# Respacing of the modulation-unit slabs in the early stages, and clock-keeping matmuls after the start phase on the tensor engine

A Trainium2 kernel in raw Bass, reviewed for correctness before it was run.

## The reference

~~~python
import jax, jax.numpy as jnp
from jax import lax
import numpy as np
D_MODEL = 2048
BATCH = 1
SEQ = 256
DEPTH = 2
CTX_LEN = 256
GRID_W = 64
HEAD_DIM = 128
N_HEADS = (D_MODEL // 2) // HEAD_DIM
N_KV_HEADS = N_HEADS // 4
GQA_GROUP = N_HEADS // N_KV_HEADS
Q_WIDTH = N_HEADS * HEAD_DIM
KV_WIDTH = N_KV_HEADS * HEAD_DIM
N_FOURIER_GROUPS = 4
FOURIER_WIDTH = D_MODEL // 2
FOURIER_GROUP_DIM = FOURIER_WIDTH // N_FOURIER_GROUPS
EVEN_IN_WIDTH = FOURIER_WIDTH + Q_WIDTH + 2 * KV_WIDTH
EVEN_MIX_WIDTH = FOURIER_WIDTH + Q_WIDTH
WINDOW = 128
BLOCK = 128
ATTN_SCALE = HEAD_DIM ** -0.5
ROPE_THETA = 10000.0
ROPE_AXIS_DIM = HEAD_DIM // 2
CONV_WIDTH = 3
CONV_DIM = D_MODEL
D_FF = 4 * D_MODEL
N_MOD = 6
NORM_EPS = 1e-6
NEG_INF = -1e30
kernel_name = "hybrid_fourier_swa_shortconv_dit"
def rmsnorm(t, gain):
    tf = t.astype(jnp.float32)
    tf = tf * lax.rsqrt(jnp.mean(tf * tf, axis=-1, keepdims=True) + NORM_EPS)
    return tf.astype(t.dtype) * gain
def modulate(t, gain, shift, scale):
    return rmsnorm(t, gain) * (1 + scale) + shift
def axial_rope_tables(n_tok):
    rows = n_tok // GRID_W
    row = jnp.repeat(jnp.arange(rows, dtype=jnp.float32), GRID_W)
    col = jnp.tile(jnp.arange(GRID_W, dtype=jnp.float32), rows)
    inv_freq = ROPE_THETA ** (-jnp.arange(0, ROPE_AXIS_DIM, 2, dtype=jnp.float32) / ROPE_AXIS_DIM)
    ang = jnp.stack([row[:, None] * inv_freq, col[:, None] * inv_freq], axis=1)
    return jnp.cos(ang), jnp.sin(ang)
def apply_axial_rope(t, cos, sin):
    b, n, h, _ = t.shape
    tf = t.astype(jnp.float32).reshape(b, n, h, 2, 2, ROPE_AXIS_DIM // 2)
    t1, t2 = tf[..., 0, :], tf[..., 1, :]
    cs, sn = cos[None, :, None], sin[None, :, None]
    out = jnp.stack([t1 * cs - t2 * sn, t2 * cs + t1 * sn], axis=-2)
    return out.reshape(b, n, h, HEAD_DIM).astype(t.dtype)
def to_heads(t, n_heads):
    return t.reshape(t.shape[0], t.shape[1], n_heads, HEAD_DIM)
def fourier_mix(u):
    b, n, _ = u.shape
    ug = u.astype(jnp.float32).reshape(b, n, N_FOURIER_GROUPS, FOURIER_GROUP_DIM)
    y = jnp.fft.fft2(ug, axes=(1, 3)).real * (n * FOURIER_GROUP_DIM) ** -0.5
    return y.reshape(b, n, FOURIER_WIDTH).astype(u.dtype)
def sink_logits(sink):
    return sink.astype(jnp.float32).reshape(N_KV_HEADS, GQA_GROUP, 1, 1)
def sink_softmax(scores, sink_l):
    m = sink_l
    for s in scores:
        m = jnp.maximum(m, s.max(axis=-1, keepdims=True))
    exps = [jnp.exp(s - m) for s in scores]
    den = jnp.exp(sink_l - m)
    for e in exps:
        den = den + e.sum(axis=-1, keepdims=True)
    return [e / den for e in exps]
def band_blocks(t):
    b, n = t.shape[:2]
    tb = t.reshape(b, n // BLOCK, BLOCK, N_KV_HEADS, HEAD_DIM)
    tp = jnp.pad(tb, ((0, 0), (1, 1), (0, 0), (0, 0), (0, 0)))
    return jnp.concatenate([tp[:, :-2], tp[:, 1:-1], tp[:, 2:]], axis=2)
def window_attention(q, k, v, k_ctx, v_ctx, sink):
    b, n = q.shape[:2]
    nb = n // BLOCK
    qb = q.reshape(b, nb, BLOCK, N_KV_HEADS, GQA_GROUP, HEAD_DIM)
    kb, vb = band_blocks(k), band_blocks(v)
    s_loc = jnp.einsum('bnqkgd,bnskd->bnkgqs', qb, kb, preferred_element_type=jnp.float32) * ATTN_SCALE
    s_ctx = jnp.einsum('bnqkgd,bckd->bnkgqc', qb, k_ctx, preferred_element_type=jnp.float32) * ATTN_SCALE
    qi = jnp.arange(BLOCK)[:, None]
    kj = jnp.arange(3 * BLOCK)[None, :]
    kpos = (jnp.arange(nb)[:, None, None] - 1) * BLOCK + kj
    valid = (jnp.abs(kj - BLOCK - qi) <= WINDOW) & (kpos >= 0) & (kpos < n)
    s_loc = jnp.where(valid[None, :, None, None], s_loc, NEG_INF)
    p_loc, p_ctx = sink_softmax([s_loc, s_ctx], sink_logits(sink))
    o = (jnp.einsum('bnkgqs,bnskd->bnqkgd', p_loc.astype(v.dtype), vb)
         + jnp.einsum('bnkgqc,bckd->bnqkgd', p_ctx.astype(v.dtype), v_ctx))
    return o.reshape(b, n, Q_WIDTH)
def context_attention(q_c, k_c, v_c, sink):
    b, m = q_c.shape[:2]
    qg = q_c.reshape(b, m, N_KV_HEADS, GQA_GROUP, HEAD_DIM)
    s = jnp.einsum('bqkgd,bckd->bkgqc', qg, k_c, preferred_element_type=jnp.float32) * ATTN_SCALE
    (p,) = sink_softmax([s], sink_logits(sink))
    o = jnp.einsum('bkgqc,bckd->bqkgd', p.astype(v_c.dtype), v_c)
    return o.reshape(b, m, Q_WIDTH)
def split_even(p):
    return jnp.split(p, [FOURIER_WIDTH, FOURIER_WIDTH + Q_WIDTH, FOURIER_WIDTH + Q_WIDTH + KV_WIDTH], axis=-1)
def short_conv_mix(u, w_in, conv_w, w_out):
    gb, gc, xv = jnp.split(u @ w_in, 3, axis=-1)
    z = gc * xv
    zp = jnp.pad(z, ((0, 0), (1, 1), (0, 0)))
    y = conv_w[0] * zp[:, :-2] + conv_w[1] * zp[:, 1:-1] + conv_w[2] * zp[:, 2:]
    return (gb * y) @ w_out
def sq_relu_mlp(u, w1, w2):
    return jnp.square(jax.nn.relu(u @ w1)) @ w2
def setup_inputs(seed: int = 0) -> dict:
    key = jax.random.key(seed)
    ks = jax.random.split(key, 16)
    n_att = (DEPTH + 1) // 2
    n_conv = DEPTH // 2
    def nrm(k, shape, fan_in):
        return jax.random.normal(k, shape, jnp.float32) * fan_in ** -0.5
    return {
        "x": jax.random.normal(ks[0], (BATCH, SEQ, D_MODEL), jnp.float32),
        "c": jax.random.normal(ks[1], (BATCH, D_MODEL), jnp.float32),
        "ctx": jax.random.normal(ks[2], (BATCH, CTX_LEN, D_MODEL), jnp.float32),
        "c_ctx": jax.random.normal(ks[3], (D_MODEL,), jnp.float32),
        "w_mod": nrm(ks[4], (DEPTH, D_MODEL, N_MOD * D_MODEL), D_MODEL),
        "b_mod": 0.01 * jax.random.normal(ks[5], (DEPTH, N_MOD * D_MODEL), jnp.float32),
        "norm_gains": 1.0 + 0.01 * jax.random.normal(ks[6], (DEPTH, 4, D_MODEL), jnp.float32),
        "att_w_in": nrm(ks[7], (n_att, D_MODEL, EVEN_IN_WIDTH), D_MODEL),
        "att_sink": jax.random.normal(ks[8], (n_att, N_HEADS), jnp.float32),
        "att_w_out": nrm(ks[9], (n_att, EVEN_MIX_WIDTH, D_MODEL), EVEN_MIX_WIDTH),
        "conv_w_in": nrm(ks[10], (n_conv, D_MODEL, 3 * CONV_DIM), D_MODEL),
        "conv_w": nrm(ks[11], (n_conv, CONV_WIDTH, CONV_DIM), CONV_WIDTH),
        "conv_w_out": nrm(ks[12], (n_conv, CONV_DIM, D_MODEL), CONV_DIM),
        "mlp_w1": nrm(ks[13], (DEPTH, D_MODEL, D_FF), D_MODEL),
        "mlp_w2": nrm(ks[14], (DEPTH, D_FF, D_MODEL), D_FF),
    }
def reference(x, c, ctx, c_ctx, w_mod, b_mod, norm_gains, att_w_in, att_sink, att_w_out,
              conv_w_in, conv_w, conv_w_out, mlp_w1, mlp_w2):
    n_tok = x.shape[1]
    cos, sin = axial_rope_tables(n_tok)
    silu_c = jax.nn.silu(c)
    silu_cc = jax.nn.silu(c_ctx)
    h_ctx = ctx
    for l in range(DEPTH):
        g = norm_gains[l]
        is_attn = l % 2 == 0
        ctx_update = any(j % 2 == 0 for j in range(l + 1, DEPTH))
        sh_m, sc_m, gt_m, sh_f, sc_f, gt_f = [t[:, None] for t in
                                              jnp.split(silu_c @ w_mod[l] + b_mod[l], N_MOD, axis=-1)]
        if is_attn or ctx_update:
            csh_m, csc_m, cgt_m, csh_f, csc_f, cgt_f = jnp.split(silu_cc @ w_mod[l] + b_mod[l], N_MOD, axis=-1)
        ux = modulate(x, g[0], sh_m, sc_m)
        if is_attn:
            a = l // 2
            w_in, w_out, sink = att_w_in[a], att_w_out[a], att_sink[a]
            uc = modulate(h_ctx, g[0], csh_m, csc_m)
            if ctx_update:
                f_c, q_c, k_c, v_c = split_even(uc @ w_in)
            else:
                k_c, v_c = jnp.split(uc @ w_in[:, FOURIER_WIDTH + Q_WIDTH:], 2, axis=-1)
            k_c, v_c = to_heads(k_c, N_KV_HEADS), to_heads(v_c, N_KV_HEADS)
            f_x, q_x, k_x, v_x = split_even(ux @ w_in)
            q_x = apply_axial_rope(to_heads(q_x, N_HEADS), cos, sin)
            k_x = apply_axial_rope(to_heads(k_x, N_KV_HEADS), cos, sin)
            v_x = to_heads(v_x, N_KV_HEADS)
            attn_x = window_attention(q_x, k_x, v_x, k_c, v_c, sink)
            mix_x = jnp.concatenate([fourier_mix(f_x), attn_x], axis=-1) @ w_out
            if ctx_update:
                attn_c = context_attention(to_heads(q_c, N_HEADS), k_c, v_c, sink)
                mix_c = jnp.concatenate([fourier_mix(f_c), attn_c], axis=-1) @ w_out
        else:
            m = l // 2
            mix_x = short_conv_mix(ux, conv_w_in[m], conv_w[m], conv_w_out[m])
            if ctx_update:
                mix_c = short_conv_mix(modulate(h_ctx, g[0], csh_m, csc_m), conv_w_in[m], conv_w[m], conv_w_out[m])
        x = x + gt_m * rmsnorm(mix_x, g[1])
        x = x + gt_f * rmsnorm(sq_relu_mlp(modulate(x, g[2], sh_f, sc_f), mlp_w1[l], mlp_w2[l]), g[3])
        if ctx_update:
            h_ctx = h_ctx + cgt_m * rmsnorm(mix_c, g[1])
            h_ctx = h_ctx + cgt_f * rmsnorm(sq_relu_mlp(modulate(h_ctx, g[2], csh_f, csc_f), mlp_w1[l], mlp_w2[l]), g[3])
    return x
_drawn_inputs = setup_inputs
def setup_inputs(seed=0):
    import zlib
    import numpy as np
    out = dict(_drawn_inputs(seed))
    spreads = {}
    factors = {'b_mod': 2.704, 'norm_gains': 3.884, 'att_sink': 8.0}
    for name, (base, spread) in spreads.items():
        noise = np.random.default_rng([zlib.crc32(name.encode()), seed]).standard_normal(out[name].shape)
        drawn = base * np.exp(spread * noise) if base else spread * noise
        out[name] = __import__('jax').numpy.asarray(drawn.astype(out[name].dtype))
    for name, factor in factors.items():
        out[name] = (out[name] * factor).astype(out[name].dtype)
    return out
~~~

## The kernel before

This version passed the check below.

Parts that the change does not touch are left out, as marked.

~~~python
from contextlib import ExitStack
import concourse.bass as bass
from concourse import mybir
F32 = mybir.dt.float32
F32R = mybir.dt.float32r
ALU = mybir.AluOpType
ACT = mybir.ActivationFunctionType
AX_X = mybir.AxisListType.X
RADD = bass.bass_isa.ReduceOp.add
P = 128
D = 2048
T = 256
KC = D // P
GW = 512
SLOTS = 4
CPS = 2
SL = KC // CPS
HEADS, KV_HEADS, HD = 8, 2, 128
GQA = HEADS // KV_HEADS
FG = 4
D_FF = 4 * D
SCALE = float(HD) ** -0.5
EPS_COL, SEL_COL, TAB_FIRST, TAB_W = 256, 258, 260, 2052
HALF = D // 2
UNIT = KC
START_SLABS = 4 * KC
START_F = 3 * KC
EARLY = 8
START_SLOTS = SLOTS + EARLY
PG_Q, PG_KV, PG_F, PG_WO = 0, 2, 3, 5
ATT_COLS = (1024, 1536, 2048, 0, 512)
PG_MLP = (9, 57)
PG_CONV, PG_CO = 41, 53
W_KV, W_F = 2 * SL, 3 * SL
def slab_of(pg):
    return SL * pg
UNITS = [(0, 4, 0), (0, 4, 1), (0, 3, 0), (0, 2, 0), (0, 2, 1), (0, 3, 1), (0, 5, 0),
         (1, 0, 0), (1, 0, 1), (1, 1, 0), (1, 1, 1), (1, 2, 0), (0, 5, 1), (1, 2, 1),
         (1, 3, 0), (1, 3, 1), (1, 4, 0), (1, 4, 1), (1, 5, 0), (1, 5, 1)]
MIX_UNITS = (2, 3)
LATE_UNIT, LATE_SLOTS = 4, 3
ACT_PAIRS = (1, 3, 5)
DVE_FIRST = 2
POOL_FIRST = 5
COLUMN_UNITS = (5, 17)
GATES = (3, 4, 6, 11, 12, 13, 18, 19)
U_WO, U_MLP0, U_CO, U_MLP1 = 5, 6, 17, 18
PAIRS = KC // 2
UNIT_AT = ((0,), (1,), (), (), (), (2,), (3,), ())
UNIT_EARLY = ((0, ((0,), (1,), (), (2,), (), (3,), (4,), ())), (5, ((0,), (1,), (), (2,), (), (3,), (4,), ())),
              (10, ((0,), (1,), (2,), (), (3,), (4,), (5,), ())), (16, ()))
def sums_before(pg):
    return 2 * pg - 1
def by_tokens(pg):
    return PG_F <= pg < PG_WO + 4 or PG_CO <= pg < PG_CO + 4 or any(
        pg0 <= pg < pg0 + 32 and (pg - pg0) % 8 >= 4 for pg0 in PG_MLP)
def copies_before(pg):
    return 2 * sum(1 for g in range(pg) if g != PG_KV and not by_tokens(g))
def halves_before(pg):
    return pg - (pg > PG_KV)
def pooled_before(un):
    if isinstance(un, int):
        return un - POOL_FIRST - sum(1 for c in COLUMN_UNITS if c < un)
    return un - (POOL_FIRST + 1)
def masks_before(un):
    return pooled_before(un) - sum(1 for g in GATES if POOL_FIRST <= g < un)
def first_slab(un):
    return (un - 3) * UNIT
def unit_col(u):
    l, v, h = UNITS[u]
    return l * 6 * KC + v * KC + h * (KC // 2)
def backbone_program(nc, x_in, c_in, ctx_in, c_ctx, w_mod, b_mod, gains, att_w_in, sink, att_w_out,
                     conv_w_in, conv_w, conv_w_out, mlp_w1, mlp_w2, tables, out):
    with ExitStack() as ctx:
        def sb(name, shape, dt=F32):
            return ctx.enter_context(nc.sbuf_tensor(name, shape, dt))
        def sem(name):
            return ctx.enter_context(nc.semaphore(name))
        x = sb("x", [P, 2, D])
        u = sb("u", [P, KC, 2 * T], F32R)
        with nc.sbuf_tensor("early", [P, EARLY, 1024], F32) as early:
            pass
        h = sb("h", [P, KC, 2 * T], F32R)
        y = sb("y", [P, KC, T])
        fq = sb("fq", [P, KC, T])
        raw = sb("raw", [P, SLOTS, 1024])
        whi = sb("whi", [P, SLOTS, 1024], F32R)
        wlo = sb("wlo", [P, SLOTS, 1024], F32R)
        mraw = sb("mraw", [P, 2, HALF])
        acc = sb("acc", [P, 2, HALF])
        red = sb("red", [P, HALF])
        kv = sb("kv", [P, D])
        tab = sb("tab", [P, TAB_W])
        tmp = [sb(f"tmp{i}", [P, 2, T]) for i in range(2)]
        diag = sb("diag", [P, 4, P])
        st = sb("st", [P, 64])
        junk = sb("junk", [P, GW])
        small = sb("small", [P, 400])
        vt = sb("vt", [P, 12 * KC])
        modc = sb("modc", [P, 2, 2 * KC])
        cs = sb("cs", [P, 2 * KC])
        sg = sb("sg", [P, 2 * KC])
        der = sb("der", [P, KC])
        t8 = sb("t8", [P, KC // 2])
        nsink = sb("nsink", [P, 2, HEADS])
        sinkr = sb("sinkr", [1, HEADS])
        sm = sb("sm", [P, 5, 2 * HEADS])
        ps = ctx.enter_context(nc.psum_tensor("ps", [P, 8, 512], F32))
        ident, ones = tab[:, 0:128], tab[:, 128:256]
        cosT, sinT = tab[:, 260:516], tab[:, 516:772]
        masks = (tab[:, 772:900], tab[:, 900:1028])
        dft = tab[:, 1028:2052].rearrange("p (k n) -> p k n", k=2)
        eps, sel = tab[:, EPS_COL:EPS_COL + 1], tab[:, SEL_COL:SEL_COL + 2]
        crs = junk[:, :].rearrange("p (k m) -> p k m", k=KC)
        cT, gT = small[:, 0:32], small[:, 32:160]
        bT, cwT = small[:, 160:352], small[:, 352:400]
        kT = kv[:, 0:1024].rearrange("p (k t) -> p k t", k=KV_HEADS)
        v = kv[:, 1024:2048].rearrange("p (k d) -> p k d", k=4)
        yf = y[:, :, :].rearrange("p c t -> p (c t)")
        ff = fq[:, :, :].rearrange("p c t -> p (c t)")
        qs = [y[:, 4 * i:4 * i + 2, :] for i in range(2)]
        qsw = [y[:, 4 * i + 2:4 * i + 4, :] for i in range(2)]
        fin = yf[:, 2048:4096].rearrange("p (a n) -> p a n", a=2)
        qh = fq[:, 0:8, :]
        prob = [yf[:, 512 * i:512 * i + 512] for i in range(2)]
        probT = [ff[:, 2048 + 1024 * i:3072 + 1024 * i].rearrange("p (k q) -> p k q", k=4) for i in range(2)]
        row = (red[:, :], acc[:, 1, :])
        mix_row = (red[:, :], ff[:, 0:HALF])
        late_sum = early[:, LATE_SLOTS, :]
        first_row = diag[:, 2, :]
        yt = yf.rearrange("p (a d) -> p a d", a=2)
        ucs = (tuple(yf[:, 1024 + GW * m:1024 + GW * (m + 1)] for m in range(2)),
               tuple(tmp[m][:, :, :].rearrange("p c t -> p (c t)") for m in range(2)))
        whole = [tmp[a][:, :, :].rearrange("p c t -> p (c t)") for a in range(2)]
        gate = (kv[:, :], ff[:, 0:D], kv[:, :], ff[:, 0:D])
        bias_row = tab[:, 1028:2052]
        sqj = [ff[:, 2048 + GW * i:2048 + GW * (i + 1)] for i in range(4)]
        mt = [fq[:, 8 + 2 * i:10 + 2 * i, :] for i in range(2)]
# ... lines 139 to 197 left out
        def right(slot, half):
            return ps[:, 4 * slot + 2 * half:4 * slot + 2 * half + 2, T:2 * T]
        def two_tiles(bank):
            return ps[:, bank, :].rearrange("p (c t) -> p c t", c=2)
        def row_of(pg, a):
            return ps[:, 4 * (pg % 2) + a, :]
# ... lines 204 to 209 left out
        def _(sp):
            def rows(t):
                return t.rearrange("(c p) -> c p", p=P)
            stage = acc[:, 0, :]
            sp.dma_start(tab[:, 0:TAB_FIRST], tables[:, 0:TAB_FIRST]).then_inc(tab_landed, 16)
            sp.dma_start(stage[0:16, 0:128], rows(c_in.rearrange("a d -> (a d)"))).then_inc(small_landed, 16)
            sp.dma_start(stage[16:32, 0:128], rows(c_ctx)).then_inc(small_landed, 16)
# ... lines 217 to 244 left out
            def stage_loads(w0, wt, row0, col0, un, n_m, l, mcol, ahead, early=False, gate_un=None):
                for i in range(4):
                    source = ahead if i == 3 else out_slab((i + 1) * GW) if wt is None else group_slabs(
                        wt, row0, col0 + (i + 1) * GW)
                    k0, at = UNIT_EARLY[i] if early else (4 * i, UNIT_AT)
                    load_step(w0 + SL * (i + 1), source, first_slab(un) + k0, k0, l, mcol, at if n_m else ())
                    if gate_un is not None and i == 0:
# ... lines 252 to 293 left out
            for w in range(SLOTS, SL):
                att_slab(w)
            sp.dma_start(tab[:, TAB_FIRST:TAB_W], tables[:, TAB_FIRST:TAB_W]).then_inc(tab_landed, 16)
            first_unit_slab(0)
            first_unit_slab(1)
# ... lines 299 to 324 left out
            gate_rows(3)
            stage_loads(slab_of(PG_WO), None, 0, 0, U_WO, 4, 0, mcol(U_WO), group_slabs(mlp_w1[0], 0, 0), True,
                        gate_un=4)
            def mlp_loads(l, u0, loop_units, ahead):
# ... lines 329 to 332 left out
                                gate_un=gate1)
                    stage_loads(w0 + q * 64 + 32, w2, q * D, 0, un + 1, n_m, ml[1], mc2, nxt, early, gate2)
                if l == 0:
                    quarter(0, u0, 4, (0, 1), 5 * D, 0, group_slabs(w1, 0, D))
                else:
                    quarter(0, u0, 4, (1, 1), 5 * D, 5 * D + HALF, group_slabs(w1, 0, D))
                with sp.Fori(1, 3) as q:
                    quarter(q, q * 2 + u0, loop_units, (1, 1), q * D - HALF, q * D,
                            group_slabs(w1, 0, q * D + D))
                quarter(3, u0 + 6, loop_units, (0, 1), 5 * D + HALF, 2 * D + HALF, ahead, True,
                        (11, 19)[l], (12, None)[l])
            ci, co = conv_w_in[0], conv_w_out[0]
            gate_rows(6)
            mlp_loads(0, U_MLP0, 4, group_slabs(ci, 0, D))
            gate_rows(13)
            for t in range(4):
                for j in range(3):
                    wt, col0 = ((ci, 2 * D + t * GW), (ci, t * GW), (ci, D + (t + 1) * GW) if t < 3 else (co, 0))[j]
                    un, k0 = conv_unit(3 * t + j)
                    load_step(slab_of(PG_CONV + 3 * t + j + 1), group_slabs(wt, 0, col0), first_slab(un) + k0, k0, 1,
                              mcol(un))
            stage_loads(slab_of(PG_CO), co, 0, 0, U_CO, 4, 1, mcol(U_CO), group_slabs(mlp_w1[1], 0, 0), True)
            gate_rows(18)
            mlp_loads(1, U_MLP1, 0, None)
            for a in range(2):
                for b in range(4):
                    sp.wait_ge(x_step, 24 + 4 * a + b + 1)
                    sp.dma_start(out[0, a * P:(a + 1) * P, b * 512:(b + 1) * 512],
                                 x[:, a, b * 512:(b + 1) * 512]).then_inc(out_stored, 16)
            sp.wait_ge(out_stored, 16 * 8)
        @block.tensor
        def _(pe):
            stage = acc[:, 0, :]
            pe.wait_ge(tab_landed, 16)
            pe.wait_ge(small_landed, 7 * 16)
            for n, col, dst in ((32, 0, 0), (128, 128, 32), (96, 256, 160), (96, 384, 256), (48, 512, 352)):
                last = pe.transpose(ps[:, 3, dst:dst + n], stage[0:n, col:col + 128], ident[0:n, 0:n])
            last.then_inc(small_t, 1)
            pe.matmul(ps[:, 2, 0:HEADS], ones[0:1, :], sinkr[:, :], start=True, stop=True).then_inc(sink_b, 1)
            def turn_pair(src, d0, b, bank, turned):
                for c in range(2):
                    for a in range(2):
                        k = 2 * b + c
                        last = pe.matmul(ps[:, bank, c * T + a * P:c * T + (a + 1) * P], src[:, a, k * P:(k + 1) * P],
                                         diag[:, d0 + a, :], start=True, stop=True)
                last.then_inc(turned, 1)
            def turn_rows(hv):
                pe.wait_ge(row_copied, hv + 1)
                if hv == 3:
                    pe.wait_ge(modc_step, 1)
                for c in range(8):
                    last = pe.matmul(ps[:, 5 if hv == 2 else 4, hv * 16 + 2 * c:hv * 16 + 2 * c + 2], row[hv % 2][:, c * P:(c + 1) * P],
                                     sel, start=True, stop=True)
                last.then_inc(row_t, 1)
            def beside_slab(w):
                if 0 <= w - PE_TURN_CTX < 8:
                    i = w - PE_TURN_CTX
                    if i == 0:
                        pe.wait_ge(diag_ready, 1)
                    if i >= 2:
                        pe.wait_ge(ctx_copied, i - 1)
                    turn_pair(yt, 2, i, 6 + i % 2, ctx_t)
                if 0 <= w - PE_TURN_X < 8:
                    i = w - PE_TURN_X
                    if i == 0:
                        pe.wait_ge(diag_ready, 2)
                        pe.wait_ge(ctx_copied, 8)
                    if i >= 2:
                        pe.wait_ge(x_copied, i - 1)
                    turn_pair(x, 0, i, 6 + i % 2, x_t)
                if w % KC == PE_TURN_ROWS and w > KC:
                    turn_rows(w // KC - 1)
            def group_slab(pg, slot, src, s):
                for half in range(2):
                    for c in range(CPS):
                        k = s * CPS + c
                        for m in (2 * half, 2 * half + 1):
                            cols = slice(c * GW + m * P, c * GW + (m + 1) * P)
                            bank = ps[:, 4 * slot + m, :]
                            pe.matmul(bank, whi[:, s % SLOTS, cols], src[:, k, :], start=(k == 0), stop=False)
                            last = pe.matmul(bank[:, 0:T], wlo[:, s % SLOTS, cols], src[:, k, 0:T], start=False,
                                             stop=(k == KC - 1))
                    if s == SL - 1 and half == 0:
                        last.then_inc(half_done, 1)
                last.then_inc(slab_used, 1)
            def first_group_slab(s):
                pe.wait_ge(lo_ready, s + 1)
                pe.wait_ge(u_ready, s + 1)
                group_slab(PG_Q, 0, u, s)
            pe.wait_ge(crs_ready, 1)
            for w in range(START_SLABS):
                hv, k = divmod(w, KC)
                beside_slab(w)
                if k == 0 and hv == 1:
                    pe.wait_ge(small_copied, 1)
                    pe.wait_ge(sink_copied, 1)
                if k == 0 and hv == 2:
                    pe.wait_ge(row_copied, 1)
                if k == 0 and hv == 3:
                    pe.wait_ge(x_copied, 8)
                pe.wait_ge(start_landed[start_slot(w)], 16 * start_rounds(w))
                for n in range(2):
                    tile = 32 * ((k + 2 * n) % 4)
                    last = pe.matmul(ps[tile:tile + 32, (0, 2, 0, 6)[hv] + n, :], crs[:, k, :],
                                     start_slab(w)[:, n * 512:(n + 1) * 512], start=(k < 4), stop=(k >= KC - 4),
                                     tile_position=(0, tile))
                last.then_inc(start_used, 1)
                if w in PE_FIRST:
                    first_group_slab(PE_FIRST.index(w))
            turn_rows(3)
            for s in range(SLOTS, SL):
                first_group_slab(s)
            def group(pg, slot, src, slab_waits=None, ahead=None):
                w0 = slab_of(pg)
                for s in range(SL):
                    if ahead is not None:
                        ahead(s)
                    pe.wait_ge(lo_ready, w0 + (s + 1))
                    if slab_waits is not None:
                        slab_waits(s)
                    group_slab(pg, slot, src, s)
            def token_group(pg, slot, src, slab_waits, closing=False, order=tuple(range(SL)), src2=None):
                w0 = slab_of(pg)
                def products(s, a):
                    for c in range(CPS):
                        k = order[s] * CPS + c
                        left_src = src2 if src2 is not None and k >= KC // 2 else src
                        high = left_src[:, k, a * P:(a + 1) * P]
                        low = left_src[:, k, T + a * P:T + (a + 1) * P]
                        cols = slice(c * GW, (c + 1) * GW)
                        o = ps[:, 4 * slot + a, :]
                        first, final = s == 0 and c == 0, s == SL - 1 and c == CPS - 1
                        pe.matmul(o, high, whi[:, s % SLOTS, cols], start=first, stop=False)
                        pe.matmul(o, high, wlo[:, s % SLOTS, cols], start=False, stop=False)
                        last = pe.matmul(o, low, whi[:, s % SLOTS, cols], start=False, stop=final)
                    return last
                def slab_waits_all(s):
                    pe.wait_ge(lo_ready, w0 + (s + 1))
                    if slab_waits is not None:
                        slab_waits(s)
                for s in range(SL - SLOTS if closing else SL):
                    slab_waits_all(s)
                    for a in range(2):
                        last = products(s, a)
                        if s == SL - 1 and a == 0:
                            last.then_inc(half_done, 1)
                    last.then_inc(slab_used, 1)
                if closing:
                    for s in range(SL - SLOTS, SL):
                        slab_waits_all(s)
                        last = products(s, 0)
                    last.then_inc(half_done, 1)
                    for s in range(SL - SLOTS, SL):
                        products(s, 1).then_inc(slab_used, 1)
            def group_kv():
                for s in range(SL):
                    pe.wait_ge(lo_ready, W_KV + s + 1)
                    pe.wait_ge(c_ready, s // 2 + 1)
                    for c in range(CPS):
                        k = s * CPS + c
                        for i, src in enumerate((u, h)):
                            for m in range(2):
                                cols = slice(c * GW + m * P, c * GW + (m + 1) * P)
                                o = ps[:, i, m * T:(m + 1) * T]
                                pe.matmul(o, whi[:, s % SLOTS, cols], src[:, k, 0:T], start=(k == 0 and m == 0),
                                          stop=False)
                                pe.matmul(o, whi[:, s % SLOTS, cols], src[:, k, T:2 * T], start=False, stop=False)
                                pe.matmul(o, wlo[:, s % SLOTS, cols], src[:, k, 0:T], start=False,
                                          stop=(k == KC - 1 and m == 1))
                            for a in range(2):
                                cols = slice(c * GW + 2 * P, (c + 1) * GW)
                                o = ps[:, 2 + i, a * T:(a + 1) * T]
                                high = src[:, k, a * P:(a + 1) * P]
                                low = src[:, k, T + a * P:T + (a + 1) * P]
                                pe.matmul(o, high, whi[:, s % SLOTS, cols], start=(k == 0 and a == 0), stop=False)
                                pe.matmul(o, high, wlo[:, s % SLOTS, cols], start=False, stop=False)
                                last = pe.matmul(o, low, whi[:, s % SLOTS, cols], start=False,
                                                 stop=(k == KC - 1 and a == 1))
                    last.then_inc(slab_used, 1)
            def as_u_comes(base):
                return lambda s: pe.wait_ge(u_ready, base + s + 1)
            group(PG_Q + 1, 1, u)
            pe.wait_ge(sum_done, 2)
            pe.wait_ge(modc_step, 4)
            group_kv()
            pe.wait_ge(sum_done, 4)
            pe.wait_ge(tab_landed, 32)
            def fourier_slab(i):
                w = W_F + i
                pe.wait_ge(lo_ready, w + 1)
                if i == SL:
                    pe.wait_ge(sum_done, sums_before(PG_F) + 2)
                for a in range(2):
                    o = ps[:, 4 + a, :]
                    for c in range(CPS):
                        k = i % SL * CPS + c
# ... lines 529 to 548 left out
            def scores(un):
# ... lines 550 to 555 left out
                pe.matmul(ps[:, un % 2, :], qh[:, hd, qt * P:(qt + 1) * P], kT[:, hd // GQA, :],
                          start=True, stop=True).then_inc(s_done, 1)
            def turn_probs(un):
                pe.wait_ge(pn_ready, un + 1)
# ... lines 560 to 563 left out
                for kt in range(4):
                    last = pe.transpose(ps[:, 2, kt * P:(kt + 1) * P], prob[un % 2][:, kt * P:(kt + 1) * P],
                                        ident)
                last.then_inc(pt_done, 1)
            def values(hd):
# ... lines 569 to 575 left out
                last.then_inc(pv_done, 1)
            def token_dft(g):
                pe.wait_ge(sum_done, sums_before(PG_F) + 2 * (g // 2 + 1))
                if g == 0:
                    pe.wait_ge(sum_done, sums_before(PG_F) + 4)
                else:
                    pe.wait_ge(fa_copied, 4 * g)
                for m in range(2):
                    for a in range(2):
                        last = pe.matmul(ps[:, 4 + m, :], fin[:, a, g * T + m * P:g * T + (m + 1) * P], dft[:, a, :],
                                         start=(a == 0), stop=(a == 1))
                    last.then_inc(fa_done, 1)
            def channel_dft(g):
                pe.wait_ge(fa_copied, 4 * g + 4)
                if g < 2:
                    pe.wait_ge(p_ready, 2 * HEADS - 1 + g)
                else:
                    pe.wait_ge(f_ready, g - 1)
                for m in range(2):
                    for i in range(4):
                        trig, kc = divmod(i, 2)
                        last = pe.matmul(ps[:, g % 2, m * T:(m + 1) * T],
                                         dft[:, kc, trig * T + m * P:trig * T + (m + 1) * P],
                                         ucs[g % 2][kc][:, trig * T:(trig + 1) * T], start=(i == 0), stop=(i == 3))
                last.then_inc(fb_done, 1)
            def unit_columns(un):
                src, pick = ((acc[:, 0, :], ones[:, 0:2]), (acc[:, 1, :], ones[:, 0:2]), (mix_row[0], sel))[un]
                for c in range(KC // 2):
                    last = pe.matmul(ps[:, 6, 16 * un + 2 * c:16 * un + 2 * c + 2], src[:, c * P:(c + 1) * P],
                                     pick, start=True, stop=True)
                if un == 2:
                    last.then_inc(columns_done, 1)
            for t in range(24):
                if t < 2 * SL:
                    fourier_slab(t)
                else:
                    stage_dft, g = DFT_ORDER[t - 2 * SL]
                    (channel_dft if stage_dft else token_dft)(g)
                if 0 <= t - 4 < 2 * HEADS:
                    turn_probs(t - 4)
                if 0 <= t - 2 < 2 * HEADS:
                    scores(t - 2)
                if t >= 7 and t % 2 and t // 2 - 3 < HEADS:
                    values(t // 2 - 3)
                for n in mix_slabs(t):
                    mix_slab(n)
                if t == 21:
                    pe.wait_ge(mix_copied, 2)
                    pe.wait_ge(m_used, UNIT)
                if t == 22:
                    pe.wait_ge(m_used, DVE_FIRST * UNIT)
                if t >= 21:
                    unit_columns(t - 21)
            def spread_gate(i, bank):
                pick, rows = ((first_row, mix_row[1]), (ones, late_sum))[i]
                for n in range(2):
                    last = pe.matmul(ps[:, bank + n, :], pick, rows[:, n * 512:(n + 1) * 512], start=True, stop=True)
                last.then_inc(gate_spread, 1)
            def sum_columns(un):
                pe.wait_ge(m_used, first_slab(un) + UNIT)
                pe.wait_ge(mod_ready, un)
                for c in range(KC // 2):
                    last = pe.matmul(ps[:, 6, 2 * c:2 * c + 2], acc[:, un % 2, c * P:(c + 1) * P], ones[:, 0:2],
                                     start=True, stop=True)
                last.then_inc(columns_done, 1)
            def out_waits(s):
                if s == 0:
                    pe.wait_ge(o_ready, HEADS)
                if s == 1:
                    pe.wait_ge(pt_copied, 2 * HEADS)
                    pe.wait_ge(first_row_ready, 1)
                    pe.wait_ge(mix_copied, 2)
                    spread_gate(0, 2)
                if s >= SL // 2:
                    pe.wait_ge(f_ready, s - SL // 2 + 1)
                if s == SL // 2 + 1:
                    pe.wait_ge(mod_ready, 3)
                    pe.wait_ge(late_used, UNIT)
                    spread_gate(1, 6)
            for i in range(4):
                if i >= 2:
                    pe.wait_ge(sum_done, sums_before(PG_WO + i - 1))
                token_group(PG_WO + i, (PG_WO + i) % 2, u,
                            (out_waits, None, None, lambda s: sum_columns(U_WO) if s == 4 else None)[i], closing=(i == 3),
                            order=OUT_ORDER, src2=h)
            def keep_clock(bank, n):
                for _ in range(n):
                    pe.matmul(ps[:, bank, :], ident, tab[:, 0:512], start=True, stop=True)
            def turns(j, slot):
                def turn_half(b, a):
                    for c in range(2):
                        k = 2 * b + c
                        last = pe.transpose(ps[:, turn_bank(slot, b), c * T + a * P:c * T + (a + 1) * P],
                                            yt[:, a, k * P:(k + 1) * P], ident)
                    if a:
                        last.then_inc(u_t, 1)
                def turn(b):
                    if b % 2 == 0:
                        pe.wait_ge(x_scaled, 6 * j + b)
                    if b in (5, 7):
                        pe.wait_ge(act_shifted, 3 * j + (b - 3) // 2)
                    elif b >= 4:
                        pe.wait_ge(u_shifted, shifts_through(j, b - 4))
                    turn_half(b, 0)
                    turn_half(b, 1)
                def ahead(s):
                    if s == 0:
                        pe.wait_ge(first_scaled, 3 * j + 1)
                        turn_half(0, 0)
                        turn_half(1, 0)
                        keep_clock(4 * (1 - slot) + 3, 4)
                        for b in range(2):
                            pe.wait_ge(first_scaled, 3 * j + 2 + b)
                            turn_half(b, 1)
                        keep_clock(4 * (1 - slot) + 3, 2)
                    elif s == 1:
                        turn(2)
                        turn(3)
                    elif s < SL - 2:
                        turn(s + 2)
                return ahead
            def mlp_groups(l):
                pg0, n0 = PG_MLP[l], 32 * l
                def quarter(q, opened=False):
                    for i in range(4):
                        if not (opened and i == 0):
                            pe.wait_ge(sum_done, q * 16 + sums_before(pg0 + i - 1))
                        start = opened and i == 0
                        group(q * 8 + (pg0 + i), (pg0 + i) % 2, u, as_u_comes((8, 24)[l]) if start else None,
                              turns(2 * l, (pg0 + 1) % 2) if start else None)
                    for i in range(4):
                        pe.wait_ge(sum_done, q * 16 + sums_before(pg0 + 4 + i - 1))
                        token_group(q * 8 + (pg0 + 4 + i), (pg0 + i) % 2, h, lambda s: pe.wait_ge(h_ready, q * 8 + (n0 + s + 1)),
                                    closing=(i == 3 and isinstance(q, int) and q == 3))
                quarter(0, opened=True)
                with pe.Fori(1, 3) as q:
                    quarter(q)
                quarter(3)
            mlp_groups(0)
            for i in range(12):
                if i:
                    pe.wait_ge(sum_done, sums_before(PG_CONV + i - 1))
                group(PG_CONV + i, (PG_CONV + i) % 2, u, None if i else as_u_comes(16),
                      None if i else turns(1, (PG_CONV + 1) % 2))
            for i in range(4):
                pe.wait_ge(sum_done, sums_before(PG_CO + i - 1))
                def slab_waits(s):
                    pe.wait_ge(conv_ready, s + 1)
                    if i == 3 and s == 4:
                        sum_columns(U_CO)
                token_group(PG_CO + i, (PG_CO + i) % 2, h, slab_waits, closing=(i == 3))
            mlp_groups(1)
        @block.scalar
        def _(act):
            def hi(w, s):
                act.wait_ge(w_landed[s], w * 4 + (16 - 4 * s))
                if not (isinstance(w, int) and w < SLOTS):
                    act.wait_ge(slab_used, w - (SLOTS - 1))
                act.activation(whi[:, s, :], raw[:, s, :], ACT.Copy).then_inc(hi_ready, 1)
            def step(w, evict=None, after=None, closing=False):
                for s in range(2 if closing else SL):
                    if s == 3 and evict:
                        evict()
                    hi(w + s, s % SLOTS)
                    if s == 3 and after:
                        after()
                if closing:
                    if evict:
                        evict()
                    if after:
                        after()
            act.wait_ge(small_copied, 1)
            act.activation(sg[:, :], cT, ACT.Exp, scale=-1.0).then_inc(silu_exp, 1)
# ... lines 749 to 755 left out
            def copy_row(hv):
# ... lines 757 to 759 left out
                if hv >= 2:
                    act.wait_ge(row_t, hv - 1)
                bank = (0, 2, 0, 6)[hv]
                act.activation(row[hv % 2].rearrange("p (m n) -> p m n", m=2), ps[:, bank:bank + 2, :],
                               ACT.Copy).then_inc(row_copied, 1)
            act.wait_ge(ctx_landed, 16)
# ... lines 766 to 1032 left out
        def _(dve):
# ... lines 1034 to 1082 left out
            def stage_units(un, n_m, i, parity, early=False):
                k0, at = UNIT_EARLY[i] if early else (4 * i, UNIT_AT)
                def f(s):
                    if n_m and s < len(at):
# ... lines 1087 to 1090 left out
            def finish_unit(un, col, masks=None):
                dve.wait_ge(unit_summed, pooled_before(un) + 1)
                dve.wait_ge(mod_ready, un)
                blocks = red[:, :].rearrange("p (c f) -> p c f", f=P)
                dve.tensor_tensor(blocks, blocks, ident.unsqueeze(1).broadcast_to([P, KC // 2, P]),
                                  ALU.mult).then_inc(unit_masked, 1)
                dve.wait_ge(unit_masked, (masks_before(un) if masks is None else masks) + 1)
# ... lines 1098 to 1148 left out
            def diagonals(d0, r):
                dve.tensor_scalar(diag[:, d0, :], ident, r[:, 0:1], None, ALU.mult)
                dve.tensor_scalar(diag[:, d0 + 1, :], ident, r[:, 1:2], None, ALU.mult).then_inc(diag_ready, 1)
            def both(a):
                return a.unsqueeze(2).broadcast_to([P, KC, 2])
# ... lines 1154 to 1390 left out
            def out_units(un):
                return lambda i: stage_units(un, 4, i, un % 2, True)
            last_stage(0, PG_WO, out_units(U_WO), slab_of(PG_MLP[0]), False, ((3,), (4,), (), (5,)))
            def boundary(j, scale, gain, shift, w0):
# ... lines 1395 to 1428 left out
            def mlp(l, u0, loop_units):
# ... lines 1430 to 1477 left out
                w1_steps(0, u0, 4)
                w2_steps(0, u0 + 1, 4, True)
                finish(u0)
                with dve.Fori(1, 3) as q:
# ... lines 1482 to 1490 left out
                def closing_units(i):
                    return stage_units(u0 + 7, loop_units, i, 1, True)
                last_stage(1 + 2 * l, pg0 + 28, closing_units, slab_of(PG_CONV) if l == 0 else None, True,
                           ((), (u0 + 6,)) if loop_units else ())
            boundary(0, 4 * KC, 2 * KC, 3 * KC, slab_of(PG_MLP[0]))
# ... lines 1496 to 1584 left out
OUT_ORDER = tuple((s + SL // 2) % SL for s in range(SL))
DFT_ORDER = ((0, 0), (0, 1), (1, 0), (0, 2), (1, 1), (0, 3), (1, 2), (1, 3))
MIX_COPIES = (10, 18)
LATE_AT = {18: (0, 1), 19: (2, 3), 20: (4, 5), 21: (6, 7, 8), 22: (9, 10, 11), 23: (12, 13, 14), 24: (15,)}
FIRST_SLABS = (((), (), (), (), (0,), (), (), (1,)), ((2,), (3,), (4,), (5,), (6,), (), (), (7,)))
FIRST_LOADS = {16: (2,), 19: (3,), 20: (4,), 21: (5,), 22: (6,), 23: (7,), 24: (8,), 27: (9,), 28: (10,), 29: (11,),
# ... lines 1591 to 1593 left out
LOAD_CTX, LOAD_X = 3, 5
PE_TURN_CTX, PE_TURN_X, PE_TURN_ROWS = 8, 20, 1
PE_FIRST = (54, 56, 58, 60)
def conv_unit(i):
    return 14 + i // 4, 4 * (i % 4)
MOD_NEEDED = (6, 11, 18)
# ... lines 1600 to 1624 left out
_INS = ["x", "c", "ctx", "c_ctx", "w_mod", "b_mod", "norm_gains", "att_w_in", "att_sink", "att_w_out", "conv_w_in",
        "conv_w", "conv_w_out", "mlp_w1", "mlp_w2"]
def kernel(**inputs):
# ... lines 1628 to 1634 left out
    args = [nc.dram_tensor(n, a.shape, _mybir.dt.from_np(a.dtype), kind="ExternalInput").ap()
            for n, a in arrays.items()]
    args.append(nc.dram_tensor("out_0_dram", (1, T, D), F32, kind="ExternalOutput").ap())
# ... lines 1638 to 1641 left out
~~~

## The change

The early stages now spread a modulation unit's sixteen slabs as six, six and four over the first three groups, instead of five, five and six, so the unit's sum is ready sooner in the third group. `keep_clock` moves up in the tensor program, and four of its discarded matmuls run between `turn_rows(3)` and the rest of the first query group. They keep the PE array busy while slabs 4 to 7 arrive, so the query group does not start at the throttled clock that the Trainium skill describes in "TensorE: Matmul & The Clock Gate".

~~~diff
--- before.py
+++ after.py
@@ -46,10 +46,10 @@
 GATES = (3, 4, 6, 11, 12, 13, 18, 19)
 U_WO, U_MLP0, U_CO, U_MLP1 = 5, 6, 17, 18
 PAIRS = KC // 2
 UNIT_AT = ((0,), (1,), (), (), (), (2,), (3,), ())
-UNIT_EARLY = ((0, ((0,), (1,), (), (2,), (), (3,), (4,), ())), (5, ((0,), (1,), (), (2,), (), (3,), (4,), ())),
-              (10, ((0,), (1,), (2,), (), (3,), (4,), (5,), ())), (16, ()))
+UNIT_EARLY = ((0, ((0,), (1,), (), (2,), (3,), (4,), (5,), ())), (6, ((0,), (1,), (), (2,), (3,), (4,), (5,), ())),
+              (12, ((0,), (1,), (2,), (3,), (), (), (), ())), (16, ()))
 def sums_before(pg):
     return 2 * pg - 1
 def by_tokens(pg):
     return PG_F <= pg < PG_WO + 4 or PG_CO <= pg < PG_CO + 4 or any(
@@ -414,8 +414,11 @@
                                              stop=(k == KC - 1))
                     if s == SL - 1 and half == 0:
                         last.then_inc(half_done, 1)
                 last.then_inc(slab_used, 1)
+            def keep_clock(bank, n):
+                for _ in range(n):
+                    pe.matmul(ps[:, bank, :], ident, tab[:, 0:512], start=True, stop=True)
             def first_group_slab(s):
                 pe.wait_ge(lo_ready, s + 1)
                 pe.wait_ge(u_ready, s + 1)
                 group_slab(PG_Q, 0, u, s)
@@ -439,8 +442,9 @@
                 last.then_inc(start_used, 1)
                 if w in PE_FIRST:
                     first_group_slab(PE_FIRST.index(w))
             turn_rows(3)
+            keep_clock(7, 4)
             for s in range(SLOTS, SL):
                 first_group_slab(s)
             def group(pg, slot, src, slab_waits=None, ahead=None):
                 w0 = slab_of(pg)
@@ -657,11 +661,8 @@
                     pe.wait_ge(sum_done, sums_before(PG_WO + i - 1))
                 token_group(PG_WO + i, (PG_WO + i) % 2, u,
                             (out_waits, None, None, lambda s: sum_columns(U_WO) if s == 4 else None)[i], closing=(i == 3),
                             order=OUT_ORDER, src2=h)
-            def keep_clock(bank, n):
-                for _ in range(n):
-                    pe.matmul(ps[:, bank, :], ident, tab[:, 0:512], start=True, stop=True)
             def turns(j, slot):
                 def turn_half(b, a):
                     for c in range(2):
                         k = 2 * b + c
~~~

## The check

The check is the build for the chip, then a run in the instruction-level simulator with its race detector on. The run must end, and the outputs must be finite and agree with the reference within bounds. The ways it can end:

A. it passes
B. a data race: two accesses to the same memory (SBUF, PSUM or DRAM) that nothing orders, a PSUM bank conflict among them
C. a semaphore race: a wait that different increments can meet, or an increment or clear that is not ordered with a wait and can change what the wait sees
D. deadlock or hang: instructions wait on each other for ever, whether the build finds the cycle, the simulator stops, or the run times out
E. NaN or inf turns up in an output or on the way
F. wrong values: finite, but they differ from the reference by more than the check allows
G. a read of memory that was never written or still holds another tile's data, or an access out of bounds
H. the build refuses the kernel: no space, an operand or instruction that the hardware rules do not allow, or a check of the builder such as low-precision accumulation
I. the chip stops the program with an error

## The review, before the run

**New `keep_clock(7, 4)`: its SBUF operands.** Each call is `pe.matmul(ps[:, bank, :], ident, tab[:, 0:512], ...)`. The stationary operand is `tab[:, 0:128]`, and the moving operand is `tab` columns 0 to 511.

`tab` is loaded by two DMAs. The first, `tab[:, 0:TAB_FIRST]` with `TAB_FIRST` = 260, is issued at the top of the sync program. The second, `tab[:, TAB_FIRST:TAB_W]`, is issued only after `for w in range(SLOTS, SL): att_slab(w)`. Columns 260 to 511 of the new read therefore belong to the second DMA.

Each DMA adds 16 to `tab_landed`. Up to the new call, the tensor engine has executed only `pe.wait_ge(tab_landed, 16)`. Its wait for the second load, `pe.wait_ge(tab_landed, 32)`, stands after `group_kv()`.

The other waits before the call are `small_landed`, `crs_ready`, `diag_ready`, `small_copied`, `sink_copied`, `start_landed`, `row_copied`, `modc_step` 1, `lo_ready` and `u_ready` up to 4, and the ctx/x copy counts. In the code shown, none of them is a consequence of the second load. An indirect order through `modc_step` would need the vector engine to wait for the full table first. That is unlikely, because the modulation columns need only `ident`, `ones` and `sel`, all below column 260.

**Timing.** `PE_FIRST` ends at 60, where PE waits for `lo_ready` 4. Raw slots for slabs 4 to 7 come free at about that time, so the sync queue can issue those four loads of 512 KiB and then the table load of about 900 KiB. PE reaches the call after start slab 63 and one row copy, roughly 2 µs later. At about 360 GB/s the four slabs alone take near 6 µs and the table 2.5 µs more. The read most likely falls while the table DMA is issued and not landed. Even if it landed in time, nothing would order the two.

The results go to bank 7 and are discarded, so final values would not show the fault. Columns not yet written would also hold NaN, which makes a NaN or unwritten-read report a rival. The old uses, inside `turns`, run long after the wait for 32.

**PSUM bank 7.** Start half 3 writes banks 6 and 7, and the scalar engine copies them in `copy_row(3)`. `turn_rows(3)` waits for `row_copied` 4 first, so that read is finished. The x turns through banks 6 and 7 are closed by `x_copied` 8 at `hv == 3`. `first_group_slab` uses slot 0, banks 0 to 3. Group `PG_Q + 1` later opens bank 7 with `start=(k == 0)` on the same engine, which overwrites the leftovers. Safe.

**Shape and rules.** 512 fp32 columns fill one bank exactly, with `start=True, stop=True`, and the operand dtypes match the old calls. `keep_clock` is now defined before both uses and is still visible to `turns`. Safe.

**`UNIT_EARLY`.** The bases are 0, 6, 12, 16 and the lists hold 6, 6, 4 and 0 entries, so slabs 0 to 15 each occur once and in order. Both `stage_loads` and `stage_units` read the same tuple, so load and consume positions agree, and a unit's `m_used` total stays 16. Safe.

**Ring of two `mraw` slots.** The densest run is four consecutive steps with one slab each. The old third list already ran three in a row at both ends. A load should wait only for a slab consumed two entries earlier, and the weight slabs for those steps were queued before it, so no cycle appears. `sum_columns(U_WO)` still waits for the full unit in group 3. Probably safe, though `load_step` is not shown.

**Numerics.** The accumulation order over `k` is unchanged and the bank 7 products are unused.

Least trust: `tab[:, 0:512]` read at `keep_clock(7, 4)`, 252 columns of it covered only by the later wait for 32.

A 5%, B 73%, C 1%, D 3%, E 7%, F 1%, G 9%, H 1%, I 0%

Forecast: B

## The result

The version failed with a data race.

~~~text
RaceCondition: Single-core race (core 0)
READ(tab) without proper synchronization with prior op WRITE(tab) that updates tab_landed to 32, but this READ only waited on tab_landed >= 16. The prior op is SDMA packets on HWDGE queue of SP (qSPDynamicHW) engines 0,1,2,3,4,5,6,7,8,9,10,11,12,13,14,15 (#82 on engine 0).
Prior Instruction I-194 :  SP DMACopy out=[dt.float32@tab_set+260:[[2052, 128], [1, 1792]]] in=[dt.float32@tables_dram_set+260:[[2052, 128], [1, 1792]]] queue=qSPDynamicHW mode=Copy oob_is_err=True cce_op=AluOpType.bypass single_packet=False ant_dge_precooked=True  update:S[tab_landed]+=16
Current Instruction I-3382 :  PE Matmult out=[dt.float32@ps_set+3584:[[4096, 128], [1, 512]]] in=[dt.float32@tab_set:[[2052, 128], [1, 512]], dt.float32@tab_set:[[2052, 128], [1, 128]]] start_tensor_calc=True stop_tensor_calc=True tile_size=(128, 128) tile_position=(0, 0) 
~~~

## The repair

A later version passed the same check. Against the failing version:

~~~diff
--- before.py
+++ after.py
@@ -409,21 +409,21 @@
                         for m in (2 * half, 2 * half + 1):
                             cols = slice(c * GW + m * P, c * GW + (m + 1) * P)
                             bank = ps[:, 4 * slot + m, :]
                             pe.matmul(bank, whi[:, s % SLOTS, cols], src[:, k, :], start=(k == 0), stop=False)
                             last = pe.matmul(bank[:, 0:T], wlo[:, s % SLOTS, cols], src[:, k, 0:T], start=False,
                                              stop=(k == KC - 1))
                     if s == SL - 1 and half == 0:
                         last.then_inc(half_done, 1)
                 last.then_inc(slab_used, 1)
-            def keep_clock(bank, n):
+            def keep_clock(bank, n, wide=512):
                 for _ in range(n):
-                    pe.matmul(ps[:, bank, :], ident, tab[:, 0:512], start=True, stop=True)
+                    pe.matmul(ps[:, bank, 0:wide], ident, tab[:, 0:wide], start=True, stop=True)
             def first_group_slab(s):
                 pe.wait_ge(lo_ready, s + 1)
                 pe.wait_ge(u_ready, s + 1)
                 group_slab(PG_Q, 0, u, s)
             pe.wait_ge(crs_ready, 1)
             for w in range(START_SLABS):
                 hv, k = divmod(w, KC)
                 beside_slab(w)
                 if k == 0 and hv == 1:
@@ -437,19 +437,19 @@
                 for n in range(2):
                     tile = 32 * ((k + 2 * n) % 4)
                     last = pe.matmul(ps[tile:tile + 32, (0, 2, 0, 6)[hv] + n, :], crs[:, k, :],
                                      start_slab(w)[:, n * 512:(n + 1) * 512], start=(k < 4), stop=(k >= KC - 4),
                                      tile_position=(0, tile))
                 last.then_inc(start_used, 1)
                 if w in PE_FIRST:
                     first_group_slab(PE_FIRST.index(w))
             turn_rows(3)
-            keep_clock(7, 4)
+            keep_clock(7, 8, T)
             for s in range(SLOTS, SL):
                 first_group_slab(s)
             def group(pg, slot, src, slab_waits=None, ahead=None):
                 w0 = slab_of(pg)
                 for s in range(SL):
                     if ahead is not None:
                         ahead(s)
                     pe.wait_ge(lo_ready, w0 + (s + 1))
                     if slab_waits is not None:
~~~

## Which parts matter

Each of these was run through the same check:

- only the part of the repair at lines 418 to 420 (from `def keep_clock(bank, n):`) of the failing version: failed with a data race, as before

## Why

**The fault.** The change adds `keep_clock(7, 4)` between `turn_rows(3)` and the rest of the first query group. Each of its matmuls reads `tab[:, 0:512]` as the moving operand.

`tab` is filled by two DMAs. The first, `sp.dma_start(tab[:, 0:TAB_FIRST], tables[:, 0:TAB_FIRST])`, stands near the top of the sync program, and `TAB_FIRST` is 260. The second, `sp.dma_start(tab[:, TAB_FIRST:TAB_W], tables[:, TAB_FIRST:TAB_W])`, comes only after `for w in range(SLOTS, SL): att_slab(w)`. Each adds 16 to `tab_landed`.

In code order the tensor engine runs `pe.wait_ge(tab_landed, 16)`, the start phase, `turn_rows(3)`, the new call, slabs 4 to 7 of the first group, `group(PG_Q + 1, 1, u)`, `group_kv()`, and only then `pe.wait_ge(tab_landed, 32)`. The wait for 16 covers columns 0 to 259. The new read also takes columns 260 to 511, which are 252 columns of the second load.

**The message.** It matches term by term.
- The prior write is a DMA to `tab_set+260` of 1792 columns, and 260 + 1792 = 2052 = `TAB_W`.
- The read is a PE matmul with a 512-column moving operand and a 128-column stationary operand, both starting at `tab_set`.
- Its output offset 3584 is 7 × 512, so it is bank 7.
- The tool says that the write takes `tab_landed` to 32 while the read "only waited on tab_landed >= 16".

The older `keep_clock` calls inside `turns` read the same columns, but they stand after the wait for 32. The helper was sound where it was called before; the new call site moved its read ahead of the wait that covered it.

**The repair.** The signature gains `wide=512`, and the call becomes `keep_clock(7, 8, T)`. With `T` = 256 the new matmuls read `tab[:, 0:256]`, which lies wholly inside the first load's 260 columns. The existing wait for 16 then orders the whole read. This is a cure: the conflicting read no longer exists.

The helper change alone was run and raced as before. That follows from its default of 512, since the unchanged call `keep_clock(7, 4)` still reads 512 columns. The argument `T` at the call is therefore the line that removes the race, and the new parameter only makes it possible.

The count going from 4 to 8 has nothing to do with the race. It keeps the streamed columns equal, since 8 × 256 = 4 × 512. A call with `T` and the old count of 4 was not run.

The new `UNIT_EARLY` spacing stays in the repaired version, which passed, so it played no part in the failure. Moving the definition of `keep_clock` up also stays.

**What is not settled.** The message lists the second DMA as the prior instruction and the matmul as the current one, but it does not tell whether that DMA was still in flight or already landed when the matmul read the table; the report is about missing order. Placing `pe.wait_ge(tab_landed, 32)` before `keep_clock(7, 4)` would also order the read, but it would hold PE until the second load lands. That was not run.

## On a chip

By the code shown, probably no wrong result: the products go to bank 7 unused, and the `PG_Q + 1` group reopens that bank with `start=(k == 0)` over all 512 columns before it adds anything. The unordered read itself would be real on a chip, since only the full completion count shows that a DMA's data has landed, but here the values read are thrown away. No chip run is shown.

## The review in hindsight

The review named both the letter and the line. The step that decided it was to split the operand at `TAB_FIRST` = 260: "Columns 260 to 511 of the new read therefore belong to the second DMA." It then placed the call between `pe.wait_ge(tab_landed, 16)` and `pe.wait_ge(tab_landed, 32)` in the tensor program, and noted that final values would not show the fault, because the results are discarded.

It also looked for an indirect order through the other waits, `modc_step` among them, and found none likely; the tool's report agrees. It cleared `UNIT_EARLY` and bank 7, and both stay in the version that passed.

Its timing paragraph, with the read falling while the load is "issued and not landed", is an estimate that the message neither confirms nor needs. The sentence "Even if it landed in time, nothing would order the two" carries the argument without it.

## What to carry to other kernels

When a helper gets an earlier call site, list every operand range it reads and find, for each part, the wait that precedes the new place in that engine's program. Where several DMAs fill a buffer on one semaphore, a wait for 16 covers at most the first piece, and not even that if the next DMA may be in flight before the wait is met, because its increments count too; for a read across the boundary, wait for the later count or take a narrower slice. Discarding the result does not exempt the read from the race check.
